# A change to a kernel

A Trainium2 kernel in raw Bass. Each change is traced through the code before it is run; then its result is given, and at the end why.

## The inputs

From the reference program:

~~~python
D_MODEL = 2048
BATCH = 1
SEQ = 256
DEPTH = 1
DEC_BATCH = 8
DEC_SEQ = 4
PAST_LEN = 256
PAGE_SIZE = 128
HEAD_DIM = 128
N_HEADS = D_MODEL // HEAD_DIM
H_A = N_HEADS // 2
H_M = N_HEADS - H_A
W_A = H_A * HEAD_DIM
W_M = H_M * HEAD_DIM
MIX_WIDTH = W_A + W_M
QK_M = 2 * W_M
N_IN = 3 * W_A + H_A + QK_M + 2 * W_M + 2 * H_M
D_FF = 128 * ((8 * D_MODEL // 3 + 127) // 128)
CONV_W = 4
MLSTM_CHUNK = 64
Q_BLOCK = 128
EPS = 1e-6
ATTN_SCALE = HEAD_DIM ** -0.5
kernel_name = 'fox_mlstm_parallel_heads_macaron_step'
~~~

The reference program's inputs, by name, type and shape:

~~~text
x_prompt: float32 [1, 256, 2048]
x_sample: float32 [8, 4, 2048]
cache_k: float32 [1, 20, 128, 8, 128]
cache_v: float32 [1, 20, 128, 8, 128]
cache_logf: float32 [1, 20, 128, 8]
state_conv: float32 [1, 8, 3, 2048]
state_C: float32 [1, 8, 8, 128, 128]
state_n: float32 [1, 8, 8, 128]
state_m: float32 [1, 8, 8]
page_table: int32 [8, 2]
g_ffn1: float32 [1, 2048]
w1_gate: float32 [1, 2048, 5504]
w1_up: float32 [1, 2048, 5504]
w1_down: float32 [1, 5504, 2048]
g_mix: float32 [1, 2048]
w_in: float32 [1, 2048, 7192]
b_fox_f: float32 [1, 8]
b_m_i: float32 [1, 8]
b_m_f: float32 [1, 8]
conv_w: float32 [1, 4, 2048]
conv_b: float32 [1, 2048]
g_q: float32 [1, 128]
g_k: float32 [1, 128]
g_out_a: float32 [1, 8, 128]
g_out_m: float32 [1, 8, 128]
w_out: float32 [1, 2048, 2048]
g_ffn2: float32 [1, 2048]
w2_gate: float32 [1, 2048, 5504]
w2_up: float32 [1, 2048, 5504]
w2_down: float32 [1, 5504, 2048]
~~~

## The kernel

This version passes the check below. Parts that the changes do not touch are left out, as marked.

~~~python
from contextlib import ExitStack
import concourse.bass as bass
from concourse import mybir
from concourse.alu_op_type import AluOpType as ALU
F32 = mybir.dt.float32
F32R = mybir.dt.float32r
I32 = mybir.dt.int32
ACT = mybir.ActivationFunctionType
AX = mybir.AxisListType
P = 128
D = 2048
KD = D // P
TP = 256
NB = 8
TS = 4
SM = NB * TS
T = TP + SM
H = 8
HD = 128
PAGE = 128
NPG = 2
F = 5504
CHUNK = 24
CW = 4
QK = 2 * H * HD
EPS = 1e-6
SCALE = float(HD) ** -0.5
BIG = 1.0e30
N_IN = 7192
COL_F_A = 3 * H * HD
COL_M = COL_F_A + H
COL_I_M = N_IN - 2 * H
UW = 1024
SLOTS = 4
NBANK = 8
EXT = CW - 1 + TP
EXTS = CW - 1 + TS
EXTW = EXT + NB * EXTS
TT = [(0, P), (1, P), (2, SM)]
class Group:
    def __init__(self, turn, index, nk, real, tiles):
        self.turn, self.index, self.real, self.tiles = turn, index, real, tiles
        self.turns = nk // SLOTS
def plan():
    turn, index, out = 0, 0, {}
    plain = [j * P for j in range(NBANK)]
    gate_up = [c for j in range(4) for c in (j * P, 512 + j * P)]
    swiglu = [("gu{}a", 6, KD, KD, gate_up), ("down{}a", 2, 24, 24, plain), ("gu{}b", 4, KD, KD, gate_up),
              ("gu{}c", 1, KD, KD, gate_up[:6]), ("down{}b", 2, 20, 19, plain)]
    mixer = [("in_a", 3, KD, KD, plain), ("in_m", 4, KD, KD, plain), ("out", 2, KD, KD, plain)]
    for n, part in ((0, swiglu), (0, mixer), (1, swiglu)):
        for name, count, nk, real, tiles in part:
# ... lines 53 to 56 left out
def build(nc, A, O):
# ... lines 58 to 60 left out
    def sem(name):
        if name not in sems:
            sems[name] = ctx.enter_context(nc.semaphore(name))
        return sems[name]
    def area(side):
        scope = ExitStack()
        return scope, lambda name, shape, dt=F32: scope.enter_context(nc.sbuf_tensor(name, shape, dt, side=side))
    def twin(side, alloc, name, shape):
        scope, s_ = area(side)
        with scope:
            rounded = s_(name + "_r", shape, F32R)
        return alloc(name, shape), rounded
    ctx.enter_context(nc.allow_non_contiguous_dma(reason="a few small transposed state vectors"))
    keep, t_ = area("left")
    ctx.enter_context(keep)
    ident, ones = t_("ident", [P, P]), t_("ones", [P, P])
    upper = t_("upper", [P, P])
    neg_upper, neg_ones = t_("neg_upper", [P, P]), t_("neg_ones", [P, P])
# ... lines 79 to 86 left out
    sel = t_("sel", [H, H, P], F32R)
    one_hot = t_("one_hot", [P, H, H])
    root, root_r = twin("left", t_, "root", [H, 2, T])
    vecs = t_("vecs", [P, 146])
    gq_scaled = t_("gq_scaled", [P, 1])
    w_gates = t_("w_gates", [P, KD, 3 * H])
    b_gates = t_("b_gates", [P, 3 * H])
    G = t_("G", [P, 3, 3 * H])
    LF = t_("LF", [P, 3, 2 * H])
    pages_sb = t_("pages_sb", [1, NB * NPG], I32)
    X = t_("X", [P, KD, T])
# ... lines 98 to 103 left out
    ps = ctx.enter_context(nc.psum_tensor("ps", [P, NBANK, 512], F32))
    V_FFN, V_MIX, V_CB, V_CW, V_GQ, V_GK, V_GA, V_GM = (0, 32), 16, 48, 64, 128, 129, 130, 138
# ... lines 106 to 108 left out
    def operand_memory(name):
        scope, r_ = area("right")
        with scope:
            return r_(name + "_hi", [P, KD, T], F32R), r_(name + "_lo", [P, KD, T], F32R)
    x_op = [operand_memory("x0"), operand_memory("x1")]
    xm_hi, xm_lo = operand_memory("xm")
    y_hi, y_lo = operand_memory("y")
    right_side, r_ = area("right")
    kmn = r_("kmn", [P, 3, H * HD])
    C = r_("C", [P, 2, NB, HD])
    v_seq = r_("v_seq", [SM, NB, HD])
    Ws, qw, qn = r_("Ws", [SM, H, SM]), r_("qw", [P, H, SM]), r_("qn", [P, H, SM])
    Wt = r_("Wt", [P, 2, 384])
    em_all, dn = r_("em_all", [P, 2, TP]), r_("dn", [P, 2, TP])
    Cp = r_("Cp", [P, 2, HD])
    r_("operand_rest", [P, 2 * KD * T - 8960])
    def swiglu_memory(n):
        scope, l_ = area("left")
        with scope:
            return dict(x=x_op[n], hid=(l_(f"hid_hi{n}", [P, CHUNK, T], F32R), l_(f"hid_lo{n}", [P, CHUNK, T], F32R)),
                        silu=l_(f"silu{n}", [P, 4, T]), prod=l_(f"prod{n}", [P, 4, T]))
    mem = [swiglu_memory(0), swiglu_memory(1)]
    scope_mixer, m_ = area("left")
    with scope_mixer:
        ya = m_("ya", [P, H, T])
        scope, l_ = area("left")
        with scope:
            qa, ka = l_("qa", [P, H, T]), l_("ka", [P, H, T])
            kn, vn = l_("kn", [P, 3, H * HD]), l_("vn", [P, 3, H * HD])
            mx, nmx, den, rden = (l_(n, [P, 2, 2]) for n in ("mx", "nmx", "den", "rden"))
            neg_c, neg_c_r = twin("left", l_, "neg_c", [H, TP])
# ... lines 140 to 146 left out
            with scope_p:
                lt = p_("lt", [P, 3, 3, 2 * H])
                w_gates_hi, w_gates_lo = (p_(n, [P, KD, 3 * H], F32R) for n in ("w_gates_hi", "w_gates_lo"))
            scope_p, p_ = area("left")
            with scope_p:
# ... lines 152 to 157 left out
            VRING = len(v_page)
# ... lines 159 to 162 left out
        with scope:
# ... lines 164 to 178 left out
            nat = l_("nat", [P, 6, H])
            n_rows = l_("n_rows", [NB * H, 2, HD])
            n0T, n_new = l_("n0T", [P, NB * H]), l_("n_new", [P, 1 + NB, H])
    right_side.close()
# ... lines 183 to 191 left out
    G_A, G_M, G_O = groups["in_a"].index, groups["in_m"].index, groups["out"].index
    def wait_bank(eng, g, turn, gi, b):
        n = len(g.tiles)
        if b < n - 1:
            eng.wait_ge(bank_done, gi * (NBANK - 1) + (b + 1 if b < n - 2 else NBANK - 1))
        else:
            eng.wait_ge(w_used, (turn + g.turns) * 2 + 2)
    def x_final(eng, n, t):
        if n == 0:
            eng.wait_ge(sem("xT_copied"), t + 1)
        else:
            g = groups["down0b" if n == 1 else "out"]
            eng.wait_ge(banks_free, NBANK + g.index * NBANK + t + 1)
    def tiles_of(w):
        return w[0].rearrange("(k p) n -> k p n", p=P)
# ... lines 207 to 209 left out
    def _(sp):
        def load_turn(turn, slots, parts, fresh=False):
            for s in slots:
                if not fresh:
                    sp.wait_ge(w_hi_ready, turn * SLOTS + (s + 1 - SLOTS))
                    sp.wait_ge(w_lo_ready, turn * SLOTS + (s + 1 - SLOTS))
                for c, src in parts(s):
                    sp.dma_start(w_raw[:, s, c:c + src.shape[-1]], src).then_inc(w_loaded[s], 32 // len(parts(s)))
        def load_group(g, turn, unit_src, start=0):
            whole = g.real // SLOTS
            with sp.Fori(start, whole) as kt:
                load_turn(turn + kt, range(SLOTS), lambda s: unit_src(kt * SLOTS + s))
            if whole < g.turns:
                load_turn(turn + whole, range(SLOTS), lambda s: unit_src(min(whole * SLOTS + s, g.real - 1)))
        def load_swiglu(n):
            def gate_up(col, w):
                return lambda k: [(0, wg[n][k, :, bass.ds(col, w)]), (512, wu[n][k, :, bass.ds(col, w)])]
            def down(k0, col):
                return lambda k: [(0, wd[n][k + k0, :, bass.ds(col, UW)])]
# ... lines 229 to 246 left out
        def columns(w, col):
            return lambda k: [(0, w[k, :, bass.ds(col, UW)])]
        def load_mixer(name, count, w, col, meanwhile=None):
            g = groups[name]
            if meanwhile:
                for kt in range(2):
                    load_turn(g.turn + kt, range(SLOTS), lambda s: columns(w, col)(kt * SLOTS + s))
                meanwhile()
                load_group(g, g.turn, columns(w, col), start=2)
            with sp.Fori(1 if meanwhile else 0, count) as i:
                load_group(g, i * g.turns + g.turn, columns(w, i * UW + col))
# ... lines 258 to 260 left out
            def load_page(cache, p, dst, loaded):
                pid = sp.value_load(pages_sb[0:1, p:p + 1], min_val=0, max_val=cache.shape[1] - 1)
                sp.dma_start(dst, cache[0][bass.ds(pid, 1), :, :, :].rearrange("a s h d -> (a s) (h d)")).then_inc(
                    loaded, 16)
# ... lines 265 to 278 left out
        def state_traffic():
            sp.wait_ge(banks_free, NBANK + G_O * NBANK)
            def load_state(h):
                sp.dma_start(C[:, h % 2, :, :], A["state_C"][0, :, h, :, :].rearrange("b d e -> d b e")).then_inc(
                    sem(f"C_loaded{h % 2}"), 16)
            load_state(0)
            load_state(1)
            for h in range(H):
# ... lines 287 to 289 left out
                if h + 2 < H:
                    sp.wait_ge(sem(f"C_stored{h % 2}"), 16 * (h // 2 + 1))
                    load_state(h + 2)
                sp.wait_ge(sem("Cp_ready"), h + 1)
                sp.dma_start(O["C_prompt"][0, 0, h, :, :], Cp[:, h % 2, :]).then_inc(sem(f"Cp_stored{h % 2}"), 16)
        load_mixer("in_a", 3, wi, 0)
# ... lines 296 to 301 left out
    SUM_X = {0: 0, 1: 16, 3: 64}
    SUM_QK, SUM_Y = 32, 48
    @block.gpsimd
    def _(pool):
        nc.gpsimd.memset(ones[:, :], 1.0).then_inc(pool_const, 1)
        nc.gpsimd.memset(ident[:, :], 0.0).then_inc(pool_const, 1)
        pool.wait_ge(pool_const, 2)
        nc.gpsimd.affine_select(out=upper[:, :], in_=ones[:, :], compare_op=ALU.is_ge, fill=0.0, base=0,
# ... lines 310 to 322 left out
        def small(dst, src):
            pool.dma_start(dst, src).then_inc(small_loaded, 16)
# ... lines 325 to 339 left out
        def store(dst, src):
            pool.dma_start(dst, src).then_inc(out_stored, 16)
# ... lines 342 to 358 left out
        pool.dma_start(conv_rows[0:24, :], A["state_conv"][0].rearrange("b r c -> (b r) c")).then_inc(sem("state_loaded"), 16)
        pool.dma_start(n_rows[:, 0, :], A["state_n"][0].rearrange("b h d -> (b h) d")).then_inc(sem("state_loaded"), 16)
        pool.dma_start(m0[:, :], A["state_m"][0].rearrange("b h -> h b")).then_inc(sem("state_loaded"), 16)
        for j in range(H, 2 * H):
# ... lines 363 to 370 left out
        for h in range(H):
            if h >= 1:
                pool.wait_ge(sem("dC_done"), 2 * h)
            nc.gpsimd.tensor_tensor(v_seq[:, :, :],
                                    vmn[0:SM, 2, h, 0:HD].unsqueeze(1).to_broadcast([SM, NB, HD]),
                                    block4[:, 0:SM:TS].unsqueeze(2).to_broadcast([SM, NB, HD]),
                                    ALU.mult).then_inc(sem("v_seq_ready"), 1)
            pool.wait_ge(sem(f"C_loaded{h % 2}"), 16 * (h // 2 + 1))
            pool.wait_ge(sem("qC_done"), h + 1)
            w_last = s_all[:, h, 0, :].rearrange("p (b t) -> p b t", t=TS)[:, :, TS - 1]
            nc.gpsimd.tensor_tensor(C[:, h % 2, :, :], C[:, h % 2, :, :],
# ... lines 382 to 408 left out
    NGRP = {"a": 6, "b": 4, "c": 1}
    @block.scalar
    def _(act):
        def split_hi(turn, slot):
            act.wait_ge(w_loaded[slot], turn * 32 + 32)
            if not (isinstance(turn, int) and turn == 0):
                act.wait_ge(w_used, turn * 2 + (slot // 2 + 1))
            nc.scalar.copy(w_hi[:, slot, :], w_raw[:, slot, :]).then_inc(w_hi_ready, 1)
        def split_turns(turn, n):
            with act.Fori(1, n) as kt:
                for s in range(SLOTS):
                    split_hi(turn + kt, s)
            split_pair(turn + n, 0)
        def split_pair(turn, s):
            split_hi(turn, s)
            split_hi(turn, s + 1)
        def split_groups(g, n, last=False):
            split_turns(g.turn, n * g.turns)
            if not last:
                split_pair(g.turn + n * g.turns, 2)
        def square(i, src):
            if i >= 2:
                act.wait_ge(sem("sum_done"), i - 1)
            nc.scalar.activation(sq[:, i % 2, :], src, ACT.Square).then_inc(sem("sq_ready"), 1)
        def operand_hi(m, t, dst):
            act.wait_ge(sem("xn_tmp"), 16 * m + t + 1)
            nc.scalar.copy(dst[:, t, :], xt[:, t % 2, :]).then_inc(sem("xn_hi"), 1)
        def sqrt(i, out, src):
            act.wait_ge(sem("mean_ready"), i + 1)
            nc.scalar.activation(out, src, ACT.Sqrt).then_inc(sem("sqrt_ready"), 1)
        def norm(n, dst_hi):
            for t in range(KD):
                x_final(act, min(n, 2), t)
                square(SUM_X[n] + t, X[:, t, :])
            sqrt((0, 1, None, 4)[n], rs[:, 1, :], rs[:, 0, :])
            for t in range(KD):
                operand_hi(n, t, dst_hi)
# ... lines 446 to 448 left out
                def group(i):
                    turn0 = i * g.turns + g.turn
                    split_turns(turn0, g.turns)
                    act.wait_ge(banks_free, (i + g.index) * NBANK + NBANK)
                    for j in range(len(g.tiles) // 2):
                        wait_bank(act, g, turn0, i + g.index, 2 * j)
                        nc.scalar.activation(mem[n]["silu"][:, j, :], ps[:, 2 * j, 0:T],
                                             ACT.Silu).then_inc(sem("silu_ready"), 1)
                    split_pair(turn0 + g.turns, 2)
# ... lines 458 to 474 left out
        def natural(dst, made, name):
            for i in range(6):
                t, half, n = i // 2, i % 2, TT[i // 2][1]
                act.wait_ge(sem(made), i + 1)
                nc.scalar.copy(dst[0:n, t, half * 512:half * 512 + 512], ps[0:n, 2 + i, :]).then_inc(sem(name), 1)
        for j in range(2 * H):
            act.wait_ge(banks_free, NBANK + G_M * NBANK)
# ... lines 482 to 488 left out
        def p_exp(h):
            act.wait_ge(sem("s_masked"), h + 1)
            b = h % 2
            for q, c0, c1 in ((0, 0, P), (1, P, 384)):
                nc.scalar.activation(Sm[:, b, c0:c1], Sm[:, b, c0:c1], ACT.Exp, bias=nmx[:, b, q:q + 1],
                                     accum_out=den[:, b, q:q + 1]).then_inc(sem("p_exp"), 1)
        def pt_copy(h):
            act.wait_ge(sem("pt_done"), h + 1)
            if h >= 2:
                act.wait_ge(sem("o_done"), h - 1)
            nc.scalar.copy(PT[:, h % 2, :], ps[:, 2 + h % 2, 0:384]).then_inc(sem("pt_ready"), 1)
        def keys_copy(p):
            act.wait_ge(sem("kpT_done"), 2 * p + 1)
            if p >= 2:
                act.wait_ge(sem("sT_done"), p - 1)
            nc.scalar.copy(kpT[:, p % 2, 0:512], ps[:, 5, :]).then_inc(sem("kpT_lo"), 1)
        for h in range(H):
            p_exp(h)
# ... lines 507 to 514 left out
        act.wait_ge(sem("sample_pT"), 1)
        nc.scalar.copy(PTs[:, :], ps[:, 0, :]).then_inc(sem("sample_pT_ready"), 1)
        nc.scalar.copy(PTn[:, :].rearrange("p (h b q) -> p b h q", h=H, b=NB),
                       ps[0:SM, 1, 0:256].rearrange("p (b h q) -> p b h q", b=NB, h=H)).then_inc(sem("sample_pT_ready"), 1)
        act.wait_ge(sem("rows_sum"), 4)
# ... lines 520 to 523 left out
        def conv_silu(j):
            act.wait_ge(sem("conv_done"), j + 1)
            act.wait_ge(sem("conv_last"), 2 * (1 + j // H))
            cb = vecs[:, V_CB + j:V_CB + j + 1]
            nc.scalar.activation(ext[:, j, 0:TP], conv_acc[:, j % 2, 0:TP], ACT.Silu, bias=cb).then_inc(sem("conv_used"), 1)
            nc.scalar.activation(ext[:, j, TP:T].rearrange("p (b t) -> p b t", t=TS),
                                 conv_acc[:, j % 2, EXT:EXTW].rearrange("p (b t) -> p b t", t=EXTS)[:, :, 0:TS],
                                 ACT.Silu, bias=cb).then_inc(sem("conv_used"), 1)
# ... lines 532 to 539 left out
        for i in range(6):
            t, half, n = i // 2, i % 2, TT[i // 2][1]
            act.wait_ge(sem("kmT_done"), i + 1)
            nc.scalar.copy(kmn[0:n, t, half * 512:half * 512 + 512], ps[0:n, i, :]).then_inc(sem("kmn_ready"), 1)
        for b in range(2):
            act.wait_ge(sem("s_all_done"), b + 1)
            nc.scalar.copy(s_all[:, 4 * b:4 * b + 4, :, :], ps[:, 6 + b, 0:384].rearrange(
                "p (h r s) -> p h r s", h=4, r=3)).then_inc(sem("s_all_ready"), 1)
        act.wait_ge(sem("ws_logits"), 1)
        nc.scalar.activation(Ws[:, :, :], Ws[:, :, :], ACT.Exp).then_inc(sem("ws_exp"), 1)
        for h in range(H):
            if h == H // 2:
                nc.scalar.activation(om[:, :, :], om[:, :, :], ACT.Sigmoid).then_inc(sem("o_sigmoid"), 1)
            act.wait_ge(sem("e_logits"), h + 1)
            for t, c0, c1 in ((0, 0, TP), (1, TP, 384)):
                nc.scalar.activation(Wt[:, h % 2, c0:c1], Wt[:, h % 2, c0:c1], ACT.Exp,
                                     bias=nat[:, t, h:h + 1]).then_inc(sem("e_exp"), 1)
            act.wait_ge(sem("em_done"), h + 1)
            if h >= 2:
                act.wait_ge(sem("h_ready"), h - 1)
            nc.scalar.copy(em_all[:, h % 2, :], ps[:, 6, 0:TP]).then_inc(sem("em_ready"), 1)
            act.wait_ge(sem("Cp_done"), h + 1)
            if h >= 2:
                act.wait_ge(sem(f"Cp_stored{h % 2}"), 16 * (h // 2))
            nc.scalar.copy(Cp[:, h % 2, :], ps[:, 7, 0:HD]).then_inc(sem("Cp_ready"), 1)
        for j in range(KD):
            if j >= H:
                act.wait_ge(sem("h_ready"), H + 1)
            square(SUM_Y + j, (ya if j < H else vm)[:, j % H, :])
        sqrt(3, root[:, :, :], rs[0:H, :, :])
        for t in range(KD):
            operand_hi(2, t, y_hi)
        split_groups(groups["out"], 2)
        norm(3, mem[1]["x"][0])
        act.wait_ge(out_stored, 12 * 16)
        swiglu(1)
        for i in range(12):
            if i % 2 == 0:
                act.wait_ge(sem("y_rows_done"), i + 1)
                t, n = TT[i // 4]
                nc.scalar.copy(y_rows[0:n, t, (i % 4) * 512:(i % 4 + 1) * 512], ps[0:n, i % 4, :]).then_inc(sem("y_rows_ready"), 1)
    @block.vector
    def _(dve):
        chain = [0]
        def link(ins):
            chain[0] += 1
            ins.then_inc(sem("dve_chain"), 1)
            dve.wait_ge(sem("dve_chain"), chain[0])
        def split_lo(turn, slot):
            dve.wait_ge(w_hi_ready, turn * SLOTS + (slot + 1))
            nc.vector.tensor_tensor(w_lo[:, slot, :], w_raw[:, slot, :], w_hi[:, slot, :].bitcast(F32),
                                    ALU.subtract).then_inc(w_lo_ready, 1)
        def split_turns(turn, n):
            with dve.Fori(1, n) as kt:
                for s in range(SLOTS):
                    split_lo(turn + kt, s)
            split_pair(turn + n, 0)
        def split_pair(turn, s):
            split_lo(turn, s)
            split_lo(turn, s + 1)
        def rsqrt_mean(i, y, v, tmp, src, width):
            nc.vector.tensor_scalar(v, src, 1.0 / width, EPS, ALU.mult, ALU.add).then_inc(sem("mean_ready"), 1)
            dve.wait_ge(sem("sqrt_ready"), i + 1)
            link(nc.vector.reciprocal(y, y))
            link(nc.vector.tensor_tensor(tmp, y, y, ALU.mult))
            link(nc.vector.scalar_tensor_tensor(tmp, v, -0.5, tmp, ALU.mult, ALU.mult))
            return nc.vector.scalar_tensor_tensor(y, tmp, 1.5, y, ALU.add, ALU.mult)
        def head_norm(j, x, gain):
            dve.wait_ge(sem("spread_done"), j + 1)
            bank = j % 2 + (0 if j < 2 * H else 1)
            return lambda out: nc.vector.scalar_tensor_tensor(out, x, gain, ps[:, bank, 0:T], ALU.mult, ALU.mult)
        def parts(x, hi, lo):
            link(nc.vector.tensor_copy(hi, x))
            return nc.vector.tensor_tensor(lo, x, hi.bitcast(F32), ALU.subtract)
        def operand_lo(m, t, dst_hi, dst_lo):
            dve.wait_ge(sem("xn_hi"), 16 * m + t + 1)
            nc.vector.tensor_tensor(dst_lo[:, t, :], xt[:, t % 2, :], dst_hi[:, t, :].bitcast(F32),
                                    ALU.subtract).then_inc(sem("xn_ready"), 1)
        def norm(n, gain, dst_hi, dst_lo):
            dve.wait_ge(sem("sum_done"), SUM_X[n] + KD)
            link(rsqrt_mean((0, 1, None, 4)[n], rs[:, 1, :], rs[:, 0, :], xt[:, 0, :], ps[:, 0, 0:T], D))
            for t in range(KD + 1):
                if t < KD:
                    if t >= 2:
                        dve.wait_ge(sem("xn_ready"), 16 * n + t - 1)
                    nc.vector.scalar_tensor_tensor(xt[:, t % 2, :], X[:, t, :], vecs[:, gain + t:gain + t + 1],
                                                   rs[:, 1, :], ALU.mult, ALU.mult).then_inc(sem("xn_tmp"), 1)
                if t >= 1:
                    operand_lo(n, t - 1, dst_hi, dst_lo)
# ... lines 629 to 631 left out
            def down(name, last=False):
                g = groups[name]
                for half in range(2):
                    split_turns(half * g.turns + g.turn, g.turns)
                    residual(g, half, 0.5)
                    if not (last and half == 1):
                        split_pair(half * g.turns + (g.turn + g.turns), 2)
# ... lines 639 to 669 left out
        def residual(g, half, scale):
            for b in range(NBANK):
                wait_bank(dve, g, half * g.turns + g.turn, half + g.index, b)
                x = X[:, half * NBANK + b, :]
                nc.vector.scalar_tensor_tensor(x, ps[:, b, 0:T], scale, x, ALU.mult, ALU.add).then_inc(banks_free, 1)
# ... lines 675 to 688 left out
        nc.vector.tensor_copy(spread[:, :].rearrange("p (b h q) -> p b h q", b=NB, h=H),
                              ident[0:SM, 0:SM].rearrange("p (b q) -> p b q", q=TS).unsqueeze(2)
                              .to_broadcast([SM, NB, H, TS]))
        nc.vector.memset(one_hot[:, :, :], 0.0).then_inc(sem("one_hot_zero"), 1)
        dve.wait_ge(sem("one_hot_zero"), 1)
        for h in range(H):
            nc.vector.memset(one_hot[:, h, h:h + 1], 1.0)
        nc.vector.tensor_copy(sel[:, :, :], ident[0:H, 0:H].unsqueeze(2).to_broadcast([H, H, P])).then_inc(const_ready, 1)
        split_pair(0, 0)
        for t in range(KD):
# ... lines 699 to 748 left out
        def s_mask(h):
            dve.wait_ge(sem("s_done"), h + 1)
            b = h % 2
            if h >= 2:
                dve.wait_ge(sem("pt_done"), h - 1)
            for q, c0, c1 in ((0, 0, P), (1, P, 384)):
                link(nc.vector.tensor_tensor(Sm[:, b, c0:c1], ps[:, b, c0:c1], mask_q[:, c0:c1], ALU.add))
                link(nc.vector.tensor_reduce(mx[:, b, q:q + 1], Sm[:, b, c0:c1], AX.X, ALU.max))
            nc.vector.tensor_scalar(nmx[:, b, :], mx[:, b, :], -1.0, None, ALU.mult).then_inc(sem("s_masked"), 1)
        def p_norm(h):
            b = h % 2
            dve.wait_ge(sem("p_exp"), 2 * (h + 1))
            link(nc.vector.reciprocal(rden[:, b, :], den[:, b, :]))
            nc.vector.tensor_scalar(Sm[:, b, 0:P], Sm[:, b, 0:P], rden[:, b, 0:1], None, ALU.mult)
            nc.vector.tensor_scalar(Sm[:, b, P:384], Sm[:, b, P:384], rden[:, b, 1:2], None,
                                    ALU.mult).then_inc(sem("p_ready"), 1)
        def o_copy(h):
            dve.wait_ge(sem("o_done"), h + 1)
            nc.vector.tensor_copy(ya[:, h, 0:TP], ps[:, 4, 0:TP]).then_inc(sem("ya_ready"), 1)
        def keys_copy(p):
            dve.wait_ge(sem("kpT_done"), 2 * p + 2)
            if p >= 2:
                dve.wait_ge(sem("sT_done"), p - 1)
            nc.vector.tensor_copy(kpT[:, p % 2, 512:1024], ps[:, 7, :]).then_inc(sem("kpT_hi"), 1)
        def queries_apart(b):
            if b >= 2:
                dve.wait_ge(sem("sT_done"), NPG * (b - 1))
            nc.vector.tensor_tensor(
                qz[:, b % 2, :].rearrange("p (h g q) -> p h g q", h=H, g=H),
                qa[:, :, TP + b * TS:TP + (b + 1) * TS].unsqueeze(1).to_broadcast([P, H, H, TS]),
                one_hot[:, :, :].unsqueeze(3).to_broadcast([P, H, H, TS]), ALU.mult).then_inc(sem("qz_ready"), 1)
        dve.wait_ge(sem("qk_normed"), 2 * H)
        queries_apart(0)
# ... lines 782 to 817 left out
        for p in range(NB * NPG):
# ... lines 819 to 821 left out
            nc.vector.tensor_tensor(
                pz[:, p % 4, :].rearrange("p (h b q) -> p h b q", h=H, b=NB),
                PTs[:, c * 256 + b * SM:c * 256 + (b + 1) * SM].rearrange("p (h q) -> p h q", h=H).unsqueeze(2)
                .to_broadcast([P, H, NB, TS]),
                one_hot[:, b, :].unsqueeze(1).unsqueeze(3).to_broadcast([P, H, NB, TS]), ALU.mult).then_inc(sem("pz_ready"), 1)
        dve.wait_ge(sem("sample_pv"), NB * NPG)
        for half in range(2):
# ... lines 829 to 844 left out
        nc.vector.tensor_tensor(ws_row[:, TP:T].rearrange("h (b t) -> h b t", t=TS), r_s,
                                R_s[:, :, TS - 1].unsqueeze(2).to_broadcast([H, NB, TS]),
                                ALU.subtract).then_inc(sem("rows_sum"), 1)
        nc.vector.tensor_tensor(s_rows[:, 0, :].rearrange("h (b t) -> h b t", t=TS),
                                m0[:, :].unsqueeze(2).to_broadcast([H, NB, TS]), R_s,
                                ALU.subtract).then_inc(sem("rows_sum"), 1)
        dve.wait_ge(sem("rows_exp"), 4)
        nc.vector.tensor_copy(s_rows[:, 1, :], nR_row[:, TP:T])
        ins = nc.vector.tensor_copy(s_rows[:, 2, :], em_row[:, TP:T])
# ... lines 854 to 862 left out
        def conv(j):
            if j >= 2:
                dve.wait_ge(sem("conv_used"), 2 * (j - 1))
            n = EXTW - CW + 1
            for c in range(CW):
                w, src, acc = vecs[:, V_CW + c * 16 + j:V_CW + c * 16 + j + 1], ext[:, j, c:c + n], conv_acc[:, j % 2, 0:n]
                if c == 0:
                    link(nc.vector.tensor_scalar(acc, src, w, None, ALU.mult))
                elif c < CW - 1:
                    link(nc.vector.scalar_tensor_tensor(acc, src, w, acc, ALU.mult, ALU.add))
                else:
                    nc.vector.scalar_tensor_tensor(acc, src, w, acc, ALU.mult, ALU.add).then_inc(sem("conv_done"), 1)
# ... lines 875 to 912 left out
        dve.wait_ge(sem("nat_done"), 1)
        nc.vector.tensor_copy(nat[:, :, :], ps[:, 1, 0:48].rearrange("p (a h) -> p a h", h=H)).then_inc(sem("nat_ready"), 1)
        dve.wait_ge(sem("s_all_ready"), 2)
        link(nc.vector.tensor_tensor(Ws[:, :, :], s_all[0:SM, :, 1, :], mask4_t[:, :].unsqueeze(1).to_broadcast([SM, H, SM]), ALU.add))
        nc.vector.tensor_tensor(Ws[:, :, :], Ws[:, :, :], nat[0:SM, 2, :].unsqueeze(2).to_broadcast([SM, H, SM]),
                                ALU.add).then_inc(sem("ws_logits"), 1)
        link(nc.vector.tensor_tensor(qw[:, :, :], ext[:, 0:H, TP:T], s_all[:, :, 0, :], ALU.mult))
        nc.vector.tensor_tensor(qn[:, :, :].rearrange("p h (b t) -> p h b t", t=TS),
                                qw[:, :, :].rearrange("p h (b t) -> p h b t", t=TS),
                                n0T[:, :].rearrange("p (b h) -> p h b", h=H).unsqueeze(3).to_broadcast([P, H, NB, TS]),
                                ALU.mult).then_inc(sem("qn_ready"), 1)
        dve.wait_ge(sem("ws_exp"), 1)
        dve.wait_ge(sem("ws_scores"), 1)
        nc.vector.tensor_tensor(Ws[:, :, :], Ws[:, :, :], ps[0:SM, 0, 0:256].rearrange("p (h s) -> p h s", h=H),
                                ALU.mult).then_inc(sem("ws_ready"), 1)
        for h in range(H):
            b = h % 2
            dve.wait_ge(sem("sm_done"), h + 1)
            nc.vector.tensor_tensor(Wt[:, b, :], ps[:, 1, 0:384], mask_t[:, :], ALU.add).then_inc(sem("e_logits"), 1)
            dve.wait_ge(sem("e_exp"), 2 * (h + 1))
            nc.vector.tensor_tensor(Wt[:, b, :], Wt[:, b, :], ps[:, 0, 0:384], ALU.mult).then_inc(sem("w_ready"), 1)
            dve.wait_ge(sem("num_done"), h + 1)
            dve.wait_ge(sem("em_ready"), h + 1)
            link(nc.vector.scalar_tensor_tensor(dn[:, b, :], ps[:, 2, TP:512], -1.0, em_all[:, b, :], ALU.mult, ALU.max))
            link(nc.vector.tensor_tensor(dn[:, b, :], ps[:, 2, TP:512], dn[:, b, :], ALU.max))
            link(nc.vector.reciprocal(dn[:, b, :], dn[:, b, :]))
            nc.vector.tensor_tensor(vm[:, h, 0:TP], ps[:, 2, 0:TP], dn[:, b, :], ALU.mult).then_inc(sem("h_ready"), 1)
            dve.wait_ge(sem("C_decayed"), h + 1)
            dve.wait_ge(sem("dC_done"), 2 * (h + 1))
            for c in range(2):
                x = C[:, b, 4 * c:4 * c + 4, :]
                nc.vector.tensor_tensor(x, x, ps[:, 3 + c, :].rearrange("p (b e) -> p b e", b=4), ALU.add).then_inc(sem("C_new"), 1)
            dve.wait_ge(sem("Cp_ready"), h + 1)
            nc.vector.tensor_copy(n_new[:, 0, h:h + 1], ps[:, 7, HD:HD + 1])
            w_last = s_all[:, h, 0, :].rearrange("p (b t) -> p b t", t=TS)[:, :, TS - 1]
            link(nc.vector.tensor_tensor(n_new[:, 1:1 + NB, h], w_last, n0T[:, h:NB * H:H], ALU.mult))
            nc.vector.tensor_tensor(n_new[:, 1:1 + NB, h], n_new[:, 1:1 + NB, h], ps[:, 7, 256:256 + NB],
                                    ALU.add).then_inc(sem("n_new_ready"), 1)
        dve.wait_ge(sem("qC_done"), H)
        dn_s, den_s = dn[:, 0, :].rearrange("p (h s) -> p h s", h=H), ps[:, 5, 256:512].rearrange("p (h s) -> p h s", h=H)
        link(nc.vector.scalar_tensor_tensor(dn_s, den_s, -1.0, s_all[:, :, 2, :], ALU.mult, ALU.max))
        link(nc.vector.tensor_tensor(dn_s, den_s, dn_s, ALU.max))
        link(nc.vector.reciprocal(dn[:, 0, :], dn[:, 0, :]))
        nc.vector.tensor_tensor(vm[:, :, TP:T], ps[:, 5, 0:256].rearrange("p (h s) -> p h s", h=H),
                                dn[:, 0, :].rearrange("p (h s) -> p h s", h=H), ALU.mult).then_inc(sem("h_ready"), 1)
        dve.wait_ge(sem("nT_done"), 1)
        nc.vector.tensor_copy(n_rows[:, 0, :], ps[0:NB * H, 0, 0:HD]).then_inc(sem("n_rows_ready"), 1)
        nc.vector.tensor_copy(n_rows[0:H, 1, :], ps[0:H, 0, HD:2 * HD]).then_inc(sem("n_rows_ready"), 1)
        for kind in ("C_stored", "Cp_stored"):
            for b in range(2):
                dve.wait_ge(sem(f"{kind}{b}"), 16 * (H // 2))
        dve.wait_ge(sem("sum_done"), SUM_Y + 2 * H)
        link(rsqrt_mean(3, root[:, :, :], rs[0:H, :, :], xt[0:H, :, :], ps[0:H, 1:3, 0:T], HD))
        parts(root[:, :, :], *root_parts).then_inc(sem("root_ready"), 1)
        for j in range(KD + 1):
            if j < KD:
                if j >= 2:
                    dve.wait_ge(sem("xn_ready"), 32 + j - 1)
# ... lines 971 to 992 left out
    def _(pe):
        mm, tr = nc.tensor.matmul, nc.tensor.transpose
# ... lines 995 to 1012 left out
        def group_products(g, i, x_hi, x_lo, x_ready):
            turn0, gi = i * g.turns + g.turn, i + g.index
            turn_products(g, turn0, gi, 0, x_hi, x_lo, True, False, x_ready)
            with pe.Fori(1, g.turns - 1) as kt:
                turn_products(g, turn0, gi, kt, x_hi, x_lo, False, False, x_ready)
            turn_products(g, turn0, gi, g.turns - 1, x_hi, x_lo, False, True, x_ready)
        def groups_products(g, count, x_hi, x_lo, x_ready):
            if count == 1:
                group_products(g, 0, x_hi, x_lo, x_ready)
            else:
                with pe.Fori(0, count) as i:
                    group_products(g, i, x_hi, x_lo, x_ready)
        def sums(i, bank, stop_start):
            pe.wait_ge(sem("sq_ready"), i + 1)
            mm(ps[:, bank, 0:T], ones[:, :], sq[:, i % 2, :], start=stop_start[0],
               stop=stop_start[1]).then_inc(sem("sum_done"), 1)
        def norm_sums(n):
            for t in range(KD):
                sums(SUM_X[n] + t, 0, (t == 0, t == KD - 1))
        def spread_row(out, h, parts, start=True):
            mm(out, sel[:, h, :], parts[0], start=start, stop=False)
            return mm(out, sel[:, h, :], parts[1], start=False, stop=True)
        def head_sums(i0, bank, heads):
            for j in heads:
                pe.wait_ge(sem("sq_ready"), i0 + j + 1)
                mm(ps[0:H, bank + j // H, 0:T], one_hot[:, j % H, :], sq[:, j % 2, :], start=j % H == 0,
                   stop=j % H == H - 1).then_inc(sem("sum_done"), 1)
        def head_spread(bank, used, used0, n):
            pe.wait_ge(sem("root_ready"), n + 1)
            for j in range(2 * H):
                if j >= 2:
                    pe.wait_ge(sem(used), used0 + j - 1)
                spread_row(ps[:, bank + j % 2, 0:T], j % H, [x[:, j // H, :] for x in root_parts]).then_inc(
                    sem("spread_done"), 1)
        def swiglu(n):
            x, hid = mem[n]["x"], mem[n]["hid"]
            xr, hr = (sem("xn_ready"), 48 * n), sem("hid_ready")
            groups_products(groups[f"gu{n}a"], 6, *x, xr)
            groups_products(groups[f"down{n}a"], 2, *hid, (hr, 43 * n))
            groups_products(groups[f"gu{n}b"], 4, *x, xr)
            groups_products(groups[f"gu{n}c"], 1, *x, xr)
            groups_products(groups[f"down{n}b"], 2, *hid, (hr, 43 * n + CHUNK))
# ... lines 1055 to 1062 left out
        pe.wait_ge(small_loaded, 16 * 16)
        tr(ps[:, 7, 0:P], vec_rows[:, 0, :], ident[:, :]).then_inc(w_used, 2)
        tr(ps[:, 7, P:P + 18], vec_rows[0:18, 1, :], ident[0:18, 0:18]).then_inc(sem("vecT_done"), 1)
        pe.wait_ge(sem("xT_copied"), KD)
        norm_sums(0)
        pe.wait_ge(sem("vecs_ready"), 1)
# ... lines 1069 to 1086 left out
        def natural(src, bank0, made, read=None):
            for i in range(6):
                (t, n), half = TT[i // 2], i % 2
                if read:
                    pe.wait_ge(sem(read), i + 1)
                for j in range(4):
                    ins = tr(ps[0:n, bank0 + i, j * P:(j + 1) * P], src(4 * half + j, t * P, n), ident[:, :])
                ins.then_inc(sem(made), 1)
# ... lines 1095 to 1106 left out
        def scores(h):
            if h >= 2:
                pe.wait_ge(sem("s_masked"), h - 1)
            for q, c0, c1 in ((0, 0, P), (1, P, 384)):
                out, n = ps[:, h % 2, c0:c1], c1 - c0
                mm(out, qa[:, h, q * P:(q + 1) * P], ka[:, h, 0:n], start=True, stop=False)
                ins = spread_row(out, h, [x[:, 0:n] for x in neg_c_parts], start=False)
            ins.then_inc(sem("s_done"), 1)
        def probs_t(h):
            pe.wait_ge(sem("p_ready"), h + 1)
            if h >= 2:
                pe.wait_ge(sem("pt_ready"), h - 1)
            for c in range(3):
                ins = tr(ps[:, 2 + h % 2, c * P:(c + 1) * P], Sm[:, h % 2, c * P:(c + 1) * P], ident[:, :])
            ins.then_inc(sem("pt_done"), 1)
        def values(h):
            pe.wait_ge(sem("pt_ready"), h + 1)
            if h >= 1:
                pe.wait_ge(sem("ya_ready"), h)
            mm(ps[:, 4, 0:TP], vn[:, 0, h * HD:(h + 1) * HD], PT[:, h % 2, 0:TP], start=True, stop=True)
            mm(ps[:, 4, P:TP], vn[:, 1, h * HD:(h + 1) * HD], PT[:, h % 2, TP:384], start=False, stop=True,
               skip_group_check=True).then_inc(sem("o_done"), 1)
        def keys_t(p):
            pe.wait_ge(sem(f"page_loaded{p % 3}"), 16 * (p // 3 + 1))
            if p >= 1:
                pe.wait_ge(sem("kpT_lo"), p)
                pe.wait_ge(sem("kpT_hi"), p)
            for half in range(2):
                for i in range(4):
                    c = (4 * half + i) * HD
                    ins = tr(ps[:, 5 + 2 * half, i * P:(i + 1) * P], page[:, p % 3, c:c + HD], ident[:, :])
                ins.then_inc(sem("kpT_done"), 1)
        def page_scores(p):
            b, c = p // NPG, p % NPG
            pe.wait_ge(sem("kpT_lo"), p + 1)
            pe.wait_ge(sem("kpT_hi"), p + 1)
            pe.wait_ge(sem("qz_ready"), b + 1)
            r, col = b % 4 * SM, b // 4 * 256 + c * P
            for h in range(H):
                ins = mm(ps[r:r + SM, 6, col:col + P], qz[:, b % 2, h * SM:(h + 1) * SM],
                         kpT[:, p % 2, h * HD:(h + 1) * HD], start=b < 4 and c == 0 and h == 0,
                         stop=True, skip_group_check=True)
            ins.then_inc(sem("sT_done"), 1)
# ... lines 1150 to 1166 left out
        add = dict(start=False, stop=True, skip_group_check=True)
        for g2 in range(2):
            r = slice(g2 * P, (g2 + 1) * P)
            o0, o1 = ps[:, 6, g2 * 256:g2 * 256 + P], ps[:, 6, g2 * 256 + P:(g2 + 1) * 256]
            mm(o0, nl_past[:, 0, r], upper[:, :], **add)
            mm(o1, nl_past[:, 0, r], ones[:, :], **add)
            mm(o1, nl_past[:, 1, r], upper[:, :], **add)
        pe.wait_ge(sem("sT_ready"), 1)
        for g2 in range(2):
            r = slice(g2 * P, (g2 + 1) * P)
            o2 = ps[:, 5, g2 * SM:(g2 + 1) * SM]
            mm(o2, STn[:, r], ident[0:SM, 0:SM], start=True, stop=True)
            mm(o2, nl_past[:, 0, r], ones[:, 0:SM], **add)
            mm(o2, nl_past[:, 1, r], ones[:, 0:SM], **add)
            mm(o2, nl_new[:, r], upper4[:, :], **add)
            ins = mm(o2, spread[:, r], mask4_q[:, :], **add)
        ins.then_inc(sem("sample_logits"), 1)
        for g2 in range(2):
            pe.wait_ge(sem("sample_p"), g2 + 1)
            tr(ps[:, 0, g2 * P:(g2 + 1) * P], Ps[:, g2, 0:P], ident[:, :])
            tr(ps[:, 0, 256 + g2 * P:256 + (g2 + 1) * P], Ps[:, g2, P:2 * P], ident[:, :])
            ins = tr(ps[0:SM, 1, g2 * P:(g2 + 1) * P], Ps[:, g2, 2 * P:T], ident[:, :])
        ins.then_inc(sem("sample_pT"), 1)
        pe.wait_ge(sem("sample_pT_ready"), 2)
# ... lines 1191 to 1200 left out
        for h in range(H):
            pe.wait_ge(sem("out_rows_ready"), 1 + h // 4)
            ins = tr(ps[:, 1, h * SM:(h + 1) * SM], out_rows[:, h * HD:(h + 1) * HD], ident[0:SM, 0:SM])
        ins.then_inc(sem("sample_oT"), 1)
        gi_ = lambda t, n=P: G[0:n, t, 2 * H:3 * H]
        for bank, up, one, up4 in ((3, neg_upper, neg_ones, neg_upper4), (4, upper, ones, upper4)):
            for t in range(2):
                o = ps[0:H, bank, t * P:(t + 1) * P]
                if bank == 3:
                    mm(o, gi_(t), ident[:, :], start=True, stop=False)
                if t == 1:
                    mm(o, lf(0, 1), one[:, :], start=bank == 4, stop=False)
                mm(o, lf(t, 1), up[:, :], start=bank == 4 and t == 0, stop=True)
            o = ps[0:H, bank, TP:T]
            if bank == 3:
                mm(o, gi_(2, SM), ident[0:SM, 0:SM], start=True, stop=False)
            mm(o, lf(2, 1, SM), up4[:, :], start=bank == 4, stop=True).then_inc(sem("rows_done"), 1)
        pe.wait_ge(sem("state_loaded"), 3 * 16)
        tr(ps[:, 0, 0:NB * H], n_rows[:, 0, :], ident[0:NB * H, 0:NB * H]).then_inc(sem("edges_done"), 1)
        for j in range(2 * H):
            ins = tr(ps[:, 5, j * 24:(j + 1) * 24], conv_rows[0:24, j * P:(j + 1) * P], ident[0:24, 0:24])
        ins.then_inc(sem("edges_done"), 1)
        pe.wait_ge(sem("ext_edges"), 2)
# ... lines 1224 to 1235 left out
        for j in range(2 * H):
            ins = tr(ps[0:27, 2 + j // 4, (j % 4) * P:(j % 4 + 1) * P], conv_last[:, j, :], ident[:, :])
            if j % 4 == 3:
                ins.then_inc(sem("conv_rows_done"), 1)
        pe.wait_ge(sem("rows_exp"), 3)
        for a, row in enumerate((r_row, ws_row)):
            for t, n in TT:
                ins = tr(ps[0:n, 1, (3 * a + t) * H:(3 * a + t + 1) * H], row[:, t * P:t * P + n], ident[0:H, 0:H])
        ins.then_inc(sem("nat_done"), 1)
        for h in range(H):
            ins = mm(ps[0:SM, 0, h * SM:(h + 1) * SM], ext[:, H + h, TP:T], ext[:, h, TP:T], start=True, stop=True)
        ins.then_inc(sem("ws_scores"), 1)
        pe.wait_ge(sem("conv_rows_ready"), 4)
        pe.wait_ge(sem("qn_ready"), 1)
        pe.wait_ge(sem("ws_ready"), 1)
        add = dict(start=False, skip_group_check=True)
        mm(ps[:, 5, 256:512], ones[:, :], qn[:, :, :], start=True, stop=True)
        mm(ps[:, 5, 256:512], ones[0:SM, :], Ws[:, :, :], stop=True, **add)
        for h in range(H):
            mm(ps[:, 5, h * SM:(h + 1) * SM], vmn[0:SM, 2, h, 0:HD], Ws[:, h, :], stop=True, **add)
        pe.wait_ge(sem("nat_ready"), 1)
        pe.wait_ge(sem("s_all_ready"), 2)
        pe.wait_ge(sem("rows_split"), 1)
        for h in range(H):
            hd = slice(h * HD, (h + 1) * HD)
            k_, q_ = ext[:, H + h, :], ext[:, h, :]
            if h >= 1:
                pe.wait_ge(sem("w_ready"), h)
            mm(ps[:, 0, 0:TP], k_[:, 0:P], q_[:, 0:TP], start=True, stop=True)
            mm(ps[:, 0, TP:384], k_[:, P:TP], q_[:, P:TP], start=True, stop=True)
            spread_row(ps[:, 1, 0:TP], h, [x[:, 0:TP] for x in nR_parts])
            spread_row(ps[:, 1, TP:384], h, [x[:, P:TP] for x in nR_parts]).then_inc(sem("sm_done"), 1)
            if h >= 1:
                pe.wait_ge(sem("em_ready"), h)
            spread_row(ps[:, 6, 0:TP], h, [x[:, 0:TP] for x in em_parts]).then_inc(sem("em_done"), 1)
            pe.wait_ge(sem(f"C_loaded{h % 2}"), 16 * (h // 2 + 1))
            for b in range(NB):
                ins = mm(ps[:, 5, h * SM + b * TS:h * SM + (b + 1) * TS], C[:, h % 2, b, :],
                         qw[:, h, b * TS:(b + 1) * TS], stop=True, **add)
            ins.then_inc(sem("qC_done"), 1)
            if h == 0:
                pe.wait_ge(sem("kw_ready"), 3)
            pe.wait_ge(sem("v_seq_ready"), h + 1)
            if h == 0:
                pe.wait_ge(sem("vmn_ones"), 1)
            if h >= 1:
                pe.wait_ge(sem("C_new"), 2 * h)
            for c in range(2):
                mm(ps[:, 3 + c, :], kmn[0:SM, 2, hd], v_seq[:, 4 * c:4 * c + 4, :], start=True,
                   stop=True).then_inc(sem("dC_done"), 1)
            if h >= 1:
                pe.wait_ge(sem("Cp_ready"), h)
                pe.wait_ge(sem("n_new_ready"), h)
            mm(ps[:, 7, 0:HD + 1], kmn[:, 0, hd], vmn[:, 0, h, :], start=True, stop=False)
            mm(ps[:, 7, 0:HD + 1], kmn[:, 1, hd], vmn[:, 1, h, :], start=False, stop=True)
            mm(ps[:, 7, 256:256 + NB], kmn[0:SM, 2, hd], block4[:, 0:SM:TS], start=True, stop=True).then_inc(
                sem("Cp_done"), 1)
            pe.wait_ge(sem("w_ready"), h + 1)
            if h >= 1:
                pe.wait_ge(sem("h_ready"), h)
            W = Wt[:, h % 2, :]
            mm(ps[:, 2, 0:TP], vmn[:, 0, h, 0:HD], W[:, 0:TP], start=True, stop=True)
            mm(ps[:, 2, P:TP], vmn[:, 1, h, 0:HD], W[:, TP:384], stop=True, **add)
            mm(ps[:, 2, TP:512], ones[:, :], W[:, 0:TP], stop=True, **add)
            mm(ps[:, 2, TP + P:512], ones[:, :], W[:, TP:384], stop=True, **add).then_inc(sem("num_done"), 1)
        pe.wait_ge(sem("n_new_ready"), H)
        tr(ps[0:NB * H, 0, 0:HD], n_new[:, 1:1 + NB, :].rearrange("p b h -> p (b h)"), ident[:, :])
        tr(ps[0:H, 0, HD:2 * HD], n_new[:, 0, :], ident[:, :]).then_inc(sem("nT_done"), 1)
        head_sums(SUM_Y, 1, range(0, H))
        pe.wait_ge(sem("h_ready"), H + 1)
        head_sums(SUM_Y, 1, range(H, 2 * H))
        head_spread(1, "xn_tmp", 32, 1)
        pe.wait_ge(sem("xn_tmp"), 48)
        pe.wait_ge(sem("n_rows_ready"), 2)
        groups_products(groups["out"], 2, y_hi, y_lo, (sem("xn_ready"), 32))
        pe.wait_ge(banks_free, NBANK + (G_O + 1) * NBANK + 1)
        norm_sums(3)
        swiglu(1)
        pe.wait_ge(banks_free, NBANK + n_groups * NBANK)
        for i in range(12):
            t, n = TT[i // 4]
            if i >= 4:
                pe.wait_ge(sem("y_rows_ready" if i % 2 == 0 else "y_rows_ready_v"), (i - 4) // 2 + 1)
            for j in range(4):
                ins = tr(ps[0:n, i % 4, j * P:(j + 1) * P], X[:, (i % 4) * 4 + j, t * P:t * P + n], ident[:, :])
            ins.then_inc(sem("y_rows_done"), 1)
    ctx.close()
_OUTS = [("y_prompt", (1, TP, D)), ("y_sample", (NB, TS, D)), ("k_prompt", (1, 1, TP, H, HD)),
# ... lines 1324 to 1328 left out
def kernel(**inputs):
# ... lines 1330 to 1334 left out
    for name, value in inputs.items():
        a = _np.ascontiguousarray(value)
        arrays[f"in_{name}"] = a
        A[name] = nc.dram_tensor(f"in_{name}", a.shape, mybir.dt.from_np(a.dtype), kind="ExternalInput").ap()
    for name, shape in _OUTS:
        O[name] = nc.dram_tensor(f"out_{name}", shape, F32, kind="ExternalOutput").ap()
# ... lines 1341 to 1344 left out
~~~

## The check

Each version is built for the chip and then run in the instruction-level simulator with its race detector on. The run must end, and the outputs must be finite and agree with the reference within bounds. A version can fail by a data race, a semaphore race, a deadlock, NaN or inf, wrong values, a read of memory that it has not written, or a refusal by the build. The simulator fills memory that was never written with NaN and refuses most reads of bytes that still belong to an earlier tile.

## Change 1, to the kernel above

~~~diff
--- before.py
+++ after.py
@@ -121,7 +121,7 @@
     Wt = r_("Wt", [P, 2, 384])
     em_all, dn = r_("em_all", [P, 2, TP]), r_("dn", [P, 2, TP])
     Cp = r_("Cp", [P, 2, HD])
-    r_("operand_rest", [P, 2 * KD * T - 8960])
+    qw_apart = [r_("qw_apart", [P, NB, SM]), qn]
     def swiglu_memory(n):
         scope, l_ = area("left")
         with scope:
@@ -558,6 +558,10 @@
             if h >= 2:
                 act.wait_ge(sem("h_ready"), h - 1)
             nc.scalar.copy(em_all[:, h % 2, :], ps[:, 6, 0:TP]).then_inc(sem("em_ready"), 1)
+            act.wait_ge(sem("qC_done"), h + 1)
+            if h >= 2:
+                act.wait_ge(sem("qC_added"), h - 1)
+            nc.scalar.copy(n_rows[0:SM, h % 2, :], ps[0:SM, 6, TP:TP + HD]).then_inc(sem("qC_rows"), 1)
             act.wait_ge(sem("Cp_done"), h + 1)
             if h >= 2:
                 act.wait_ge(sem(f"Cp_stored{h % 2}"), 16 * (h // 2))
@@ -925,10 +929,22 @@
         dve.wait_ge(sem("ws_scores"), 1)
         nc.vector.tensor_tensor(Ws[:, :, :], Ws[:, :, :], ps[0:SM, 0, 0:256].rearrange("p (h s) -> p h s", h=H),
                                 ALU.mult).then_inc(sem("ws_ready"), 1)
+        def queries_by_sequence(h):
+            if h == 1:
+                dve.wait_ge(sem("dn_summed"), 1)
+            if h >= 2:
+                dve.wait_ge(sem("qC_done"), h - 1)
+            nc.vector.tensor_tensor(
+                qw_apart[h % 2][:, :, :].rearrange("p b (g t) -> p b g t", g=NB),
+                qw[:, h, :].rearrange("p (g t) -> p g t", g=NB).unsqueeze(1).to_broadcast([P, NB, NB, TS]),
+                one_hot[:, :, :].unsqueeze(3).to_broadcast([P, NB, NB, TS]), ALU.mult).then_inc(sem("qw_apart"), 1)
+        queries_by_sequence(0)
         for h in range(H):
             b = h % 2
             dve.wait_ge(sem("sm_done"), h + 1)
             nc.vector.tensor_tensor(Wt[:, b, :], ps[:, 1, 0:384], mask_t[:, :], ALU.add).then_inc(sem("e_logits"), 1)
+            if h + 1 < H:
+                queries_by_sequence(h + 1)
             dve.wait_ge(sem("e_exp"), 2 * (h + 1))
             nc.vector.tensor_tensor(Wt[:, b, :], Wt[:, b, :], ps[:, 0, 0:384], ALU.mult).then_inc(sem("w_ready"), 1)
             dve.wait_ge(sem("num_done"), h + 1)
@@ -948,7 +964,7 @@
             link(nc.vector.tensor_tensor(n_new[:, 1:1 + NB, h], w_last, n0T[:, h:NB * H:H], ALU.mult))
             nc.vector.tensor_tensor(n_new[:, 1:1 + NB, h], n_new[:, 1:1 + NB, h], ps[:, 7, 256:256 + NB],
                                     ALU.add).then_inc(sem("n_new_ready"), 1)
-        dve.wait_ge(sem("qC_done"), H)
+        dve.wait_ge(sem("qC_added"), H)
         dn_s, den_s = dn[:, 0, :].rearrange("p (h s) -> p h s", h=H), ps[:, 5, 256:512].rearrange("p (h s) -> p h s", h=H)
         link(nc.vector.scalar_tensor_tensor(dn_s, den_s, -1.0, s_all[:, :, 2, :], ALU.mult, ALU.max))
         link(nc.vector.tensor_tensor(dn_s, den_s, dn_s, ALU.max))
@@ -1250,12 +1266,16 @@
         pe.wait_ge(sem("ws_ready"), 1)
         add = dict(start=False, skip_group_check=True)
         mm(ps[:, 5, 256:512], ones[:, :], qn[:, :, :], start=True, stop=True)
-        mm(ps[:, 5, 256:512], ones[0:SM, :], Ws[:, :, :], stop=True, **add)
+        mm(ps[:, 5, 256:512], ones[0:SM, :], Ws[:, :, :], stop=True, **add).then_inc(sem("dn_summed"), 1)
         for h in range(H):
             mm(ps[:, 5, h * SM:(h + 1) * SM], vmn[0:SM, 2, h, 0:HD], Ws[:, h, :], stop=True, **add)
         pe.wait_ge(sem("nat_ready"), 1)
         pe.wait_ge(sem("s_all_ready"), 2)
         pe.wait_ge(sem("rows_split"), 1)
+        def add_qC(h):
+            pe.wait_ge(sem("qC_rows"), h + 1)
+            mm(ps[:, 5, h * SM:(h + 1) * SM], n_rows[0:SM, h % 2, :], ident[0:SM, 0:SM], stop=True,
+               **add).then_inc(sem("qC_added"), 1)
         for h in range(H):
             hd = slice(h * HD, (h + 1) * HD)
             k_, q_ = ext[:, H + h, :], ext[:, h, :]
@@ -1269,10 +1289,14 @@
                 pe.wait_ge(sem("em_ready"), h)
             spread_row(ps[:, 6, 0:TP], h, [x[:, 0:TP] for x in em_parts]).then_inc(sem("em_done"), 1)
             pe.wait_ge(sem(f"C_loaded{h % 2}"), 16 * (h // 2 + 1))
+            pe.wait_ge(sem("qw_apart"), h + 1)
+            if h >= 1:
+                pe.wait_ge(sem("qC_rows"), h)
             for b in range(NB):
-                ins = mm(ps[:, 5, h * SM + b * TS:h * SM + (b + 1) * TS], C[:, h % 2, b, :],
-                         qw[:, h, b * TS:(b + 1) * TS], stop=True, **add)
+                ins = mm(ps[0:SM, 6, TP:TP + HD], qw_apart[h % 2][:, b, :], C[:, h % 2, b, :], start=b == 0, stop=b == NB - 1)
             ins.then_inc(sem("qC_done"), 1)
+            if h >= 1:
+                add_qC(h - 1)
             if h == 0:
                 pe.wait_ge(sem("kw_ready"), 3)
             pe.wait_ge(sem("v_seq_ready"), h + 1)
@@ -1298,6 +1322,7 @@
             mm(ps[:, 2, P:TP], vmn[:, 1, h, 0:HD], W[:, TP:384], stop=True, **add)
             mm(ps[:, 2, TP:512], ones[:, :], W[:, 0:TP], stop=True, **add)
             mm(ps[:, 2, TP + P:512], ones[:, :], W[:, TP:384], stop=True, **add).then_inc(sem("num_done"), 1)
+        add_qC(H - 1)
         pe.wait_ge(sem("n_new_ready"), H)
         tr(ps[0:NB * H, 0, 0:HD], n_new[:, 1:1 + NB, :].rearrange("p b h -> p (b h)"), ident[:, :])
         tr(ps[0:H, 0, HD:2 * HD], n_new[:, 0, :], ident[:, :]).then_inc(sem("nT_done"), 1)
~~~

### Trace

**1. The diff, hunk by hunk.**
- Memory: `operand_rest` is replaced by `qw_apart = [r_("qw_apart", [P, NB, SM]), qn]`.
- ACT head loop: a new copy of `ps[0:SM, 6, TP:TP + HD]` to `n_rows[0:SM, h % 2, :]`. It waits on `qC_done` and `qC_added`, and increments `qC_rows`.
- DVE: new `queries_by_sequence(h)`, which reads `qw` and `one_hot`, writes `qw_apart[h % 2]`, waits on `dn_summed` and `qC_done`, and increments `qw_apart`. It is called for 0 before the loop and for h+1 inside it.
- DVE tail: the wait on `qC_done` H becomes `qC_added` H.
- PE: `dn_summed` is added to the second bank 5 matmul, and `add_qC` is defined (bank 5, from `n_rows` and `ident`).
- PE head loop: waits on `qw_apart` and `qC_rows`; the qC products move from bank 5 to bank 6, partitions 0-31, columns 256-383; `add_qC(h - 1)` follows them.
- PE after the loop: `add_qC(H - 1)`.

**2. Space.** `operand_rest` held 2·16·288 − 8960 = 256 floats. `qw_apart` holds 8·32 = 256 floats. The total is unchanged. The region overlaps the mixer operands. DVE first writes it after `s_all_ready` and `ws_scores`, both downstream of PE work issued after the in_m products, and TensorE matmuls complete in program order. Closed.

**3. Contents of `qw_apart`.** The output is viewed as p, b, g, t. The inputs are `qw[:, h, :]` repeated over b, and `one_hot[:, b, g]`, which is 1 only for b = g. Slice b therefore holds the four queries of sequence b at columns 4b..4b+3 and zero elsewhere. Eight products with `start=b == 0` sum into [32, 128], with row 4b+t equal to q·C_b. `qw` was written under `link`, so the same-engine read is waited for. The values are right.

**4. Reuse of `qn` and of the two slots.** Can DVE overwrite `qn` while PE reads it? Call h=1 waits for `dn_summed` 1, carried by the matmul after the one that reads `qn`; matmuls complete in order. At h=2, `qC_done` ≥ 1 means head 0's products have finished with slot 0. At h=7, `qC_done` ≥ 6 covers head 5. Each is closed by its wait.

**5. `n_rows` as a staging buffer.** Its loaded state was read by `tr(ps[:, 0, 0:NB * H], n_rows[:, 0, :], ...)` before the loop, and ACT's first write follows `qC_done` 1. At h=2 ACT waits for `qC_added` 1; at h=7, for 6. DVE later rewrites `n_rows` after `nT_done`, which PE issues after `add_qC(7)`. The shapes for `add_qC` are lhsT [32, 128] and rhs [32, 32], giving [128, 32] as needed. No hazard here.

**6. Accumulation bits.** Bank 5 columns 0-255 received the `Ws` products with `start=False` after the bank's clearing matmul, so their bits are set and `add_qC` adds. In bank 6 the qC product with `start=True` clears quadrant 0's bits, but the em group is already complete in issue order and the clear leaves data alone. The next em `start=True` likewise arrives after the earlier qC group is complete. Values survive.

**7. Does anything cycle?** At h=0 PE needs `qw_apart` 1, made before DVE's loop. PE at h=1 needs `qw_apart` 2, made in DVE's trip 0 after `sm_done` 1 and `dn_summed` 1, both already issued by PE. PE also needs `qC_rows` 1, which ACT makes after `em_done` 1 and `qC_done` 1. A middle trip, h=4: DVE's `queries_by_sequence(5)` needs `qC_done` 4, from head 3. ACT at h=4 needs `qC_added` 3, made by PE in its trip 3. The last, `add_qC(7)`, needs `qC_rows` 8, which needs `qC_done` 8 and `qC_added` 6, both earlier on PE. Nothing waits on its own future.

**8. Who else touches bank 6 while qC is written?** PE at head h issues, in order:
`spread_row(ps[:, 6, 0:TP], ...).then_inc(sem("em_done"), 1)`, then waits for `C_loaded`, `qw_apart` ≥ h+1 and (h ≥ 1) `qC_rows` ≥ h, then `mm(ps[0:SM, 6, TP:TP + HD], ...)`.
ACT waits for `em_done` ≥ h+1 and runs `nc.scalar.copy(em_all[:, h % 2, :], ps[:, 6, 0:TP]).then_inc(sem("em_ready"), 1)`.
At h=0 the relevant PE waits are `C_loaded0` 16 and `qw_apart` 1. Neither follows ACT's copy: `qw_apart` 1 is produced by DVE before its loop. Once `em_done` reaches 1, ACT may read bank 6, partitions 0-127, while PE writes bank 6, partitions 0-31.
The columns differ (0-255 against 256-383), but the Trainium skill's PSUM page says a TensorE write and a ScalarE read in the same bank and 32-partition quadrant collide even on disjoint columns, and that guarding must be by bank and quadrant.

**9. Does some other wait order them?** PE's wait for this head's `em_ready` (value h+1) comes only in the next trip, before the next em spread. `qC_rows` ≥ h is the previous head's copy, which precedes this head's em copy on ACT. At h=1, `qw_apart` 2 comes from DVE after `e_logits` 1, not after em copy 1. At h=7, `qw_apart` 8 is made in DVE's trip 6, before ACT's em copy 7 can be implied. The pair is unordered in all eight trips. Before the change, qC went to bank 5, which nobody read until the end, so bank 6 was protected by `em_ready` alone.

**10. The other direction.** ACT's new read of `ps[0:SM, 6, TP:TP + HD]` for head h comes after `em_ready` h+1. PE's next em spread waits only for `em_ready` ≥ h+1, and its `qC_rows` wait comes after that spread. `w_ready` h+1 and `h_ready` h come from DVE, whose preceding waits in those trips include `e_exp` and `em_ready`, not this head's `qC_rows`. This is a second bank 6 conflict, though intervening PE work makes overlap in time less likely. DVE reads nothing in bank 6 here.

**11. Is such sharing already tolerated by the printed kernel?** In bank 7, DVE waits for `Cp_ready` before reading column `HD`, separating two readers on disjoint columns, and PE waits for both `Cp_ready` and `n_new_ready` before rewriting. That matches bank-level guarding. No unguarded sharing was found in the neighbouring head-loop lines.

**12. Weighing.** Space, contents, slots, accumulation and progress hold. The bank 6 conflict in steps 8 and 9 is first met at head 0. PE can go straight from em into qC if C and `qw_apart` are ready, just as ACT begins a 256-column read. Step 10 comes later. The forecast is a data race of the PSUM bank kind; the remaining doubt is whether the actual run or detector exposes that unordered pair.

Verdict before the run: it fails with a data race (chance of passing: 9 in 100).

### Result

The version failed with a data race.

~~~text
PsumBankConflict: PSUM bank conflict (core 0): Activation READ(ps) and the earlier PE WRITE(ps) both use PSUM bank 6, partitions 0-31, and nothing orders them: the earlier instruction is PE instruction #9770 and engine Activation is only synchronized with PE instructions through #9762.
Prior Instruction I-10411 :  PE Matmult out=[dt.float32@ps_set+3328:[[4096, 32], [1, 128]]] in=[dt.float32@C_set+896:[[2048, 128], [1, 128]], dt.float32@qw_apart_set+224:[[256, 128], [1, 32]]] start_tensor_calc=False stop_tensor_calc=True tile_size=(128, 32) tile_position=(0, 0)  update:S[qC_done]++1
Current Instruction I-3153 : ACT TensorCopy wait:S[em_done]>=1 out=[dt.float32@em_all_set:[[512, 128], [1, 256]]] in=[dt.float32@ps_set+3072:[[4096, 128], [1, 256]]]  update:S[em_ready]++1
  F
~~~

## Trying a fix

Step 8 found it: PE #9770, head 0's last qC product at ps+3328, and ACT's em copy at ps+3072 share bank 6; ACT is synchronized only through #9762. PE needs `em_ready` h+1 before qC. Step 10's reverse pair needs `qC_rows` h before the next em spread.

~~~diff
--- before.py
+++ after.py
@@ -1287,10 +1287,9 @@
             spread_row(ps[:, 1, TP:384], h, [x[:, P:TP] for x in nR_parts]).then_inc(sem("sm_done"), 1)
             if h >= 1:
-                pe.wait_ge(sem("em_ready"), h)
+                pe.wait_ge(sem("qC_rows"), h)
             spread_row(ps[:, 6, 0:TP], h, [x[:, 0:TP] for x in em_parts]).then_inc(sem("em_done"), 1)
             pe.wait_ge(sem(f"C_loaded{h % 2}"), 16 * (h // 2 + 1))
             pe.wait_ge(sem("qw_apart"), h + 1)
-            if h >= 1:
-                pe.wait_ge(sem("qC_rows"), h)
+            pe.wait_ge(sem("em_ready"), h + 1)
             for b in range(NB):
                 ins = mm(ps[0:SM, 6, TP:TP + HD], qw_apart[h % 2][:, b, :], C[:, h % 2, b, :], start=b == 0, stop=b == NB - 1)
~~~

Bank 6 now alternates strictly: em spread, em copy, qC products, qC copy, next em spread. The new wait could deadlock, but `em_ready` h+1 needs only `em_done`, `e_logits` and earlier-head results, and `qC_rows` h needs `qC_done` h and `qC_added` h-2, all already issued by PE. No space or count changes. The remaining risk is a hidden second fault in `n_rows` or the reused operand memory, whose left-out neighbours cannot be checked. Chance of passing: 88 in 100.

The patched version passed the check.

The pass confirms that the two waits order bank 6 in both directions and that no deadlock or second fault follows; the version was not run on a chip. It cures the fault. PE's qC products can no longer overlap ACT's em copy, nor its two `Exp` instructions before it, and each em spread waits for the previous qC copy. No run tested the two waits apart. The printed head loop shows no other place to mend.

## Why change 1 failed

The rule is in the message and on the Trainium skill's page about PSUM: two engines need an order per bank and 32-partition quadrant, even on disjoint columns. Before change 1, `em_ready` protected bank 6, and the qC products went to bank 5, where their sums are read only after `qC_done` H.

A chip would be harmed when the accesses overlap: the skill page measures `PSUM_COLLISION` and wrong data for readers. The overlap itself was not run on a chip.

The trace in hindsight. The forecast before the run was right. Step 8 decided it, and step 9 holds that no other wait orders the pair. Step 10's second conflict, ACT's read of `ps[0:SM, 6, TP:TP + HD]` against the next em spread, holds against the code, but no message names it. The patched version orders it too, with `qC_rows` h before that spread. The result settles step 12's doubt whether the detector exposes the unordered pair.

To carry over. When a product is moved into unused columns of a PSUM bank, list every reader and writer of that bank and quadrant on other engines, and find a wait, or a chain of waits, for each pair in both directions; disjoint columns do not count.
